# A change to a kernel

A Trainium2 kernel in Tile. Each change is traced through the code before it is run; then its result is given, and at the end why.

## The inputs

From the reference program:

~~~python
D_MODEL = 1024
BATCH = 1
SEQ = 1024
DEPTH = 1
N_MEM = 256
EPS = 1e-6
HEAD_DIM = 64
DIL_PATTERNS = ((128, 1), (512, 4), (2048, 16))
N_GROUPS = len(DIL_PATTERNS)
ATTN_SLOTS = 4
ATTN_HEADS = N_GROUPS * ATTN_SLOTS
ATTN_WIDTH = ATTN_HEADS * HEAD_DIM
ATTN_OUT = ATTN_SLOTS * HEAD_DIM
ROT_DIM = HEAD_DIM // 4
ROPE_THETA = 500000.0
CONV_WIDTH = 768
CONV_K = 3
MEM_HEADS = 4
MEM_HEAD_DIM = 128
MEM_WIDTH = MEM_HEADS * MEM_HEAD_DIM
N_BRANCH = 3
IN_SIZES = (ATTN_WIDTH, ATTN_WIDTH, ATTN_WIDTH, CONV_WIDTH, CONV_WIDTH, CONV_WIDTH,
            MEM_WIDTH, N_BRANCH * D_MODEL)
IN_COLS = sum(IN_SIZES)
IN_SPLITS = tuple(int(c) for c in np.cumsum(IN_SIZES)[:-1])
N_EXPERT_GROUPS = 4
EXPERTS_PER_GROUP = 8
N_EXPERTS = N_EXPERT_GROUPS * EXPERTS_PER_GROUP
TOP_K = 2
EXPERT_FF = 512
MOE_BLOCK = 256
kernel_name = 'hybrid_dilated_conv_mem_hmoe_block'
~~~

The reference program's inputs, by name, type and shape:

~~~text
x: float32 [1, 1024, 1024]
mem: float32 [1, 256, 1024]
positions: int32 [1, 1024]
g_mix: float32 [1, 1024]
g_mem: float32 [1, 1024]
w_in: float32 [1, 1024, 8192]
g_qn_attn: float32 [1, 64]
g_kn_attn: float32 [1, 64]
w_conv: float32 [1, 3, 768]
w_mem_kv: float32 [1, 1024, 1024]
g_qn_mem: float32 [1, 128]
g_kn_mem: float32 [1, 128]
w_proj_attn: float32 [1, 256, 1024]
w_proj_conv: float32 [1, 768, 1024]
w_proj_mem: float32 [1, 512, 1024]
w_out: float32 [1, 1024, 1024]
g_ffn: float32 [1, 1024]
w_router_group: float32 [1, 1024, 4]
b_router_group: float32 [1, 4]
w_router_expert: float32 [1, 1024, 32]
b_router_expert: float32 [1, 32]
w_gate: float32 [1, 32, 1024, 512]
w_up: float32 [1, 32, 1024, 512]
w_down: float32 [1, 32, 512, 1024]
~~~

## The kernel

This version passes the check below. Parts that the changes do not touch are left out, as marked.

~~~python
import math
from fractions import Fraction
from contextlib import ExitStack
import numpy as np
import concourse.bass as bass
import concourse.tile as tile
from concourse import mybir
from concourse.masks import make_identity
from concourse._compat import with_exitstack
F32 = mybir.dt.float32
F32R = mybir.dt.float32r
BF = mybir.dt.bfloat16
I32 = mybir.dt.int32
U32 = mybir.dt.uint32
AF = mybir.ActivationFunctionType
OP = mybir.AluOpType
AX = mybir.AxisListType
PSUM = bass.MemoryType.PSUM
DRAM = bass.MemoryType.DRAM
P = 128
S = 1024
D = 1024
NT = S // P
KT = D // P
# ... lines 25 to 32 left out
NE = 32
EFF = 512
CAP = 128
# ... lines 36 to 39 left out
class WStream:
    def __init__(self, nc, raw, hl, raw_bufs, hl_bufs):
        self.nc, self.raw, self.hl = nc, raw, hl
        self.raw_bufs, self.hl_bufs = raw_bufs, hl_bufs
        self.specs, self.raws, self.parts = [], {}, {}
        self.n_raw = self.n_split = self.n_done = 0
    def add(self, shape, loads):
        self.specs.append((shape, loads))
        return len(self.specs) - 1
# ... lines 49 to 52 left out
        t = self.raw.tile([P, 512], F32, name="wraw", tag="wraw")
        for lo, hi, sh, src in loads:
# ... lines 55 to 58 left out
        self.raws[i] = t[:, :n]
# ... lines 60 to 66 left out
        t = self.hl.tile([P, 2, 512], F32R, name="whl", tag="whl")
        self.nc.scalar.activation(t[:, 0, :n], r, AF.Copy)
        self.nc.vector.tensor_tensor(t[:, 1, :n], r, t[:, 0, :n].bitcast(F32), OP.subtract)
        self.parts[i] = t
# ... lines 71 to 76 left out
    def get(self, i):
        while self.n_split <= i:
            assert self.n_split < self.n_done + self.hl_bufs
            self._split()
        return self.parts[i]
    def done(self, i):
        assert i == self.n_done
        self.n_done += 1
        self.parts.pop(i)
        self.pump()
    def pump(self, k=1):
        while k > 0 and self.n_split < min(len(self.specs), self.n_done + self.hl_bufs):
            self._split()
            k -= 1
class Emit:
    def __init__(self):
        self.t = 0
        self.q = []
        self.hooks = []
    def later(self, n, fn):
        self.q.append((self.t + n, len(self.q), fn))
    def _due(self, all_=False):
        while True:
            for k, (t, _, fn) in enumerate(self.q):
                if all_ or t <= self.t:
                    self.q.pop(k)
# ... lines 103 to 112 left out
    def flush(self):
        while self.q:
# ... lines 115 to 117 left out
def tile_hybrid_block(ctx, tc, x, mem, positions, g_mix, g_mem, w_in, g_qn_attn, g_kn_attn,
                      w_conv, w_mem_kv, g_qn_mem, g_kn_mem, w_proj_attn, w_proj_conv,
                      w_proj_mem, w_out, g_ffn, w_rg, b_rg, w_re, b_re, w_gate, w_up, w_down,
                      out):
    nc = tc.nc
    ctx.enter_context(tc.manual_schedule())
# ... lines 124 to 128 left out
    w_gate, w_up, w_down = w_gate[0], w_up[0], w_down[0]
    const = ctx.enter_context(tc.tile_pool(name="const", bufs=1))
    small = ctx.enter_context(tc.tile_pool(name="small", bufs=3))
    bigA = ctx.enter_context(tc.tile_pool(name="bigA", bufs=4))
    bigB = ctx.enter_context(tc.tile_pool(name="bigB", bufs=4))
    r8 = ctx.enter_context(tc.tile_pool(name="r8", bufs=6))
    m8 = ctx.enter_context(tc.tile_pool(name="m8", bufs=2))
    mm = ctx.enter_context(tc.tile_pool(name="mm", bufs=4, space=PSUM))
    tr = ctx.enter_context(tc.tile_pool(name="tr", bufs=2, space=PSUM))
    sm = ctx.enter_context(tc.tile_pool(name="sm", bufs=2, space=PSUM))
    dram = ctx.enter_context(tc.tile_pool(name="dram", bufs=1, space=DRAM))
    stat_d = dram.tile([S, 3, 8], F32, name="stat_d")
    hbuf = dram.tile([S, D], F32, name="hbuf")
    ybuf = dram.tile([2 * S, D], F32, name="ybuf")
    kv_d = dram.tile([P, 2 * D], F32, name="kv_d")
    E = Emit()
    def a8(name, dt=F32):
        return bigA.tile([P, 2, 1024], dt, name=name, tag="a8")
# ... lines 147 to 150 left out
    def trb(name="trb"):
        return tr.tile([P, 512], F32, name=name, tag="tr")
    def smb(name="smb"):
        return sm.tile([P, 512], F32, name=name, tag="sm")
    def st(shape, name, dt=F32, bufs=None):
        return small.tile(shape, dt, name=name, tag=name, **({"bufs": bufs} if bufs else {}))
    def bc_rows(ap, n):
        return bass.AP(tensor=ap.tensor, offset=ap.offset, ap=[[0, P], [1, n]])
    def rsqrt(ss, n, inv_d):
        a = st([P, n], f"rq_a{n}")
        nc.vector.tensor_scalar(a, ss, inv_d, EPS, op0=OP.mult, op1=OP.add)
        y = st([P, n], f"rq_y{n}")
        nc.vector.tensor_scalar(y.bitcast(I32), a.bitcast(I32), -0.5, float(0x5F3759DF),
                                op0=OP.mult, op1=OP.add)
        t = st([P, n], f"rq_t{n}")
        for _ in range(3):
            nc.vector.scalar_tensor_tensor(t, y, -0.5, y, op0=OP.mult, op1=OP.mult)
            nc.vector.tensor_tensor(t, t, a, OP.mult)
            nc.vector.scalar_tensor_tensor(y, t, 1.5, y, op0=OP.add, op1=OP.mult)
        return y
    def mm3(ps, l, r, first, last):
        (lh, ll), (rh, rl) = l, r
        nc.tensor.matmul(ps, lhsT=lh, rhs=rh, start=first, stop=False)
        nc.tensor.matmul(ps, lhsT=lh, rhs=rl, start=False, stop=False)
        nc.tensor.matmul(ps, lhsT=ll, rhs=rh, start=False, stop=last)
    def split(hi, lo, src, g=None):
        if g is None:
            nc.scalar.activation(hi, src, AF.Copy)
            nc.vector.tensor_tensor(lo, src, hi.bitcast(F32), OP.subtract)
        else:
            nc.scalar.activation(hi, src, AF.Copy, scale=g)
            nc.vector.scalar_tensor_tensor(lo, src, g, hi.bitcast(F32), op0=OP.mult, op1=OP.subtract)
    ident = const.tile([P, P], F32, name="ident")
    make_identity(nc, ident)
    jp = const.tile([P, 256], F32, name="jp")
    nc.gpsimd.iota(jp, pattern=[[1, 256]], base=0, channel_multiplier=-1,
                   allow_small_or_imprecise_dtypes=True)
    wc = const.tile([P, 6, 3], F32, name="wc")
# ... lines 189 to 197 stand in the diff
    W = {}
    def plan_qkv(g):
        W["qk", g] = []
        for kt in range(KT):
            W["qk", g].append(ws.add([2, 256], [
                (0, 256, (256,), w_in_k[:, kt, C_Q + g * 256:C_Q + (g + 1) * 256]),
                (256, 512, (256,), w_in_k[:, kt, C_K + g * 256:C_K + (g + 1) * 256])]))
        W["v", g] = [blk(w_in_k, 2 * c, 2, C_V + g * 256, 256) for c in range(4)]
    def plan_proj(b, wp, nk):
        wpk = wp.rearrange("(k p) c -> p k c", p=P)
        W["proj", b] = []
# ... lines 209 to 212 left out
    def plan_conv():
        W["conv"] = []
        for j in range(6):
            W["conv"].append([ws.add([3, 128], [
                (0, 384, (3, 128),
                 w_in_k[:, kt, C_CONV:C_CONV + 2304].rearrange("p (s c) -> p s c", s=3)
                 [:, :, j * 128:(j + 1) * 128])]) for kt in range(KT)])
    def plan_wide(key, wk, c0):
        W[key] = [blk(wk, kt, 1, c0, 512) for kt in range(KT)]
# ... lines 222 to 239 left out
    hT = [r8.tile([P, 2, S], F32R, name=f"hT{k}", tag="r8") for k in range(6)]
    hT += [m8.tile([P, 2, S], F32R, name=f"hT{k}", tag="m8") for k in range(6, 8)]
    def hcols(kt, sl):
        return hT[kt][:, 0, sl], hT[kt][:, 1, sl]
    def head_norm(pool, ps, g_tile, bufs):
        sq = smb("sq")
        nc.scalar.activation(sq, ps, AF.Square)
        ss = st([P, 4], "ss4")
        nc.vector.tensor_reduce(ss, sq.rearrange("p (h d) -> p h d", d=MH), AX.X, OP.add)
        y = rsqrt(ss, 4, 1.0 / MH)
        qn = pool.tile([P, 4, MH], F32, name="mqn", tag="mqn", bufs=bufs)
        nc.vector.tensor_tensor(qn, ps.rearrange("p (h d) -> p h d", d=MH),
                                y[:, :, None].to_broadcast([P, 4, MH]), OP.mult)
        nc.gpsimd.tensor_tensor(qn, qn, g_tile[:, None, :].to_broadcast([P, 4, MH]), OP.mult)
        return qn
    def row_norm(rows, junk):
        n = len(rows)
        ss = st([P, n], f"ssr{n}")
        for i, r in enumerate(rows):
            nc.scalar.activation(junk, r, AF.Square, accum_out=ss[:, i:i + 1])
        y = rsqrt(ss, n, 1.0 / D)
        for i, r in enumerate(rows):
            nc.vector.tensor_scalar(r, r, y[:, i:i + 1], None, op0=OP.mult)
    xt = [a8("xt") for _ in range(4)]
# ... lines 264 to 269 left out
    ws.start()
    for i in range(4, NT):
        nc.gpsimd.dma_start(xrow[i], x[i * P:(i + 1) * P])
    gT = const.tile([P, 2, KT], F32, name="gT")
# ... lines 274 to 276 left out
    t0 = t0s.enter_context(tc.tile_pool(name="t0", bufs=1))
    junk = t0.tile([P, D], BF, name="junk")
# ... lines 279 to 282 left out
    memv = [m_.rearrange("p s (k m) -> p s k m", k=4) for m_ in memT]
# ... lines 284 to 286 left out
    for kp in range(4):
        p = trb()
        for b_ in range(2):
            for a in range(2):
                kt = 2 * kp + b_
                nc.tensor.transpose(p[:, (2 * b_ + a) * P:(2 * b_ + a + 1) * P],
                                    xm[:, a, kt * P:(kt + 1) * P], ident)
        for b_ in range(2):
            kt = 2 * kp + b_
            v_ = memv[kt // 4]
            split(v_[:, 0, kt % 4], v_[:, 1, kt % 4], p[:, b_ * 256:(b_ + 1) * 256],
                  gT[:, 1, kt:kt + 1])
    def mem_kv(key, m_):
        def u():
            ps = bank()
            for kt in range(KT):
                w = ws.get(W[key][kt])
                v_ = memv[kt // 4]
# ... lines 305 to 324 left out
        for kt in range(KT):
# ... lines 326 to 341 left out
    def rope_tables():
        with tc.tile_pool(name="rt", bufs=1) as rt:
# ... lines 344 to 353 left out
            def parts(unit, bits, n):
# ... lines 355 to 395 left out
    at = ExitStack()
# ... lines 397 to 402 left out
    nc.vector.tensor_scalar(mtmp, jp, 0.0, None, op0=OP.is_ge)
    nc.vector.scalar_tensor_tensor(maskI, jp, 128.0, mtmp, op0=OP.is_le, op1=OP.mult)
# ... lines 405 to 410 left out
    for m_ in (maskI, maskE, mask3):
# ... lines 412 to 416 left out
    def qk_chain(g, t, ps):
        dil = DILS[g]
        sq = smb("sq")
        nc.scalar.activation(sq, ps, AF.Square)
        ss = st([P, 8], "ss8")
# ... lines 422 to 437 left out
        def tp():
# ... lines 439 to 444 left out
            for c, dst in ((0, qT[g]), (1, kT[g])):
                for pr in range(2):
                    src = p[:, (2 * c + pr) * P:(2 * c + pr + 1) * P].rearrange(
# ... lines 448 to 477 left out
        for T in range(NT):
# ... lines 479 to 491 left out
    def softmax_unit(ps, nh, nk, mask, qt, h0, g):
        pt = atp.tile([P, 512], F32, name="pt", tag="pt", bufs=3)
        sg = statg[g]
        for h in range(nh):
            c = slice(h * nk, (h + 1) * nk)
            nc.vector.tensor_tensor_reduce(out=pt[:, c], in0=ps[h], in1=mask, scale=1.0,
                                           scalar=-3e38, op0=OP.add, op1=OP.max,
                                           accum_out=sg[:, qt, 0, h0 + h:h0 + h + 1])
        nb = st([P, 4], "nb")
        nc.vector.tensor_scalar(nb[:, :nh], sg[:, qt, 0, h0:h0 + nh], -0.125, None, op0=OP.mult)
        for h in range(nh):
            c = slice(h * nk, (h + 1) * nk)
            nc.scalar.activation(pt[:, c], pt[:, c], AF.Exp, bias=nb[:, h:h + 1], scale=0.125,
                                 accum_out=sg[:, qt, 1, h0 + h:h0 + h + 1])
# ... lines 506 to 648 left out
        nc.scalar.activation(ee, ee, AF.Exp, scale=0.125)
# ... lines 650 to 657 left out
        for hf in range(2):
# ... lines 659 to 679 left out
    def gate_mm(chunks, jj, o, last):
        pg = bank()
        for kt in range(KT):
# ... lines 683 to 690 left out
        for kt in range(nk):
# ... lines 692 to 700 left out
    def gate0(cb, jj, hf, o, last):
        if len(merged) <= cb:
            merged.append(a8("merged"))
        def u():
            pg = gate_mm(W["gate0"][cb], jj, o, last)
# ... lines 706 to 708 left out
    def proj0(cb, jj, hf, o, last):
        def u():
            pp = proj_mm([W["proj0"][cb]], 2, oT, jj, o, last)
            m_ = merged[cb][:, jj, o]
# ... lines 713 to 715 left out
    def project(b, nk, zT, tp_):
        for cb in range(4):
            gch, pch = W["proj", b][cb]
            for jj, hf, o, last in halves:
                def u(jj=jj, o=o, last=last):
                    pg = gate_mm(gch, jj, o, last)
# ... lines 722 to 724 left out
                    m_ = merged[cb][:, jj, o]
# ... lines 726 to 733 left out
    with tc.tile_pool(name="oT1p", bufs=1) as o1p:
        oT1 = o1p.tile([P, 2, S], F32R, name="oT1")
        with tc.tile_pool(name="ftp", bufs=1) as ftp:
# ... lines 737 to 745 left out
    with tc.tile_pool(name="zp", bufs=1) as zp:
        zT = [b8(f"zT{j}", F32R) for j in range(4)]
        zT += [zp.tile([P, 2, S], F32R, name=f"zT{j}", tag=f"zT{j}") for j in range(4, 6)]
        with tc.tile_pool(name="cvp", bufs=1) as cv:
# ... lines 750 to 752 left out
            for j in range(6):
                cxs = {}
                def cpart(s, hf, j=j):
                    ps = bank()
                    o = slice(hf * 512, (hf + 1) * 512)
                    for kt in range(KT):
                        w = ws.get(W["conv"][j][kt])
                        c = s * P
                        mm3(ps, (w[:, 0, c:c + P], w[:, 1, c:c + P]), hcols(kt, o),
                            kt == 0, kt == KT - 1)
                        if s == 1 and hf == 1:
                            ws.done(W["conv"][j][kt])
                    if s == 0:
                        cxs[hf] = cv.tile([P, 512], F32, name="cx", tag="cx", bufs=2)
                        nc.scalar.activation(cxs[hf], ps, AF.Copy)
                    elif s == 2:
                        nc.vector.tensor_tensor(up[:, 1 + hf * 512:1 + (hf + 1) * 512], ps, cxs[hf],
                                                OP.mult)
                    else:
                        y = cv.tile([P, 512], F32, name="yc", tag="cx", bufs=2)
                        nc.scalar.activation(y, up[:, hf * 512:hf * 512 + 512], AF.Copy,
                                             scale=wc[:, j, 0:1])
                        for kk in (1, 2):
                            nc.vector.scalar_tensor_tensor(y, up[:, hf * 512 + kk:hf * 512 + kk + 512],
# ... lines 777 to 779 left out
                        split(zT[j][:, 0, o], zT[j][:, 1, o], y)
                    ws.pump(2)
                for s in (0, 2, 1):
                    for hf in range(2):
                        E.unit(lambda s=s, hf=hf: cpart(s, hf))
        with tc.tile_pool(name="pjc", bufs=2) as pj:
            project(1, 6, zT, pj)
    mps = ExitStack()
    mp = mps.enter_context(tc.tile_pool(name="mp", bufs=1))
    kvs = mp.tile([P, 2 * D], F32, name="kvs")
    nc.gpsimd.dma_start(kvs, kv_d)
    kmT = kvs[:, 0:D].rearrange("p (h m) -> p h m", h=4)
    vm = kvs[:, D:2 * D].rearrange("p (k c) -> p k c", k=2)
    gqm = mp.tile([P, MH], F32, name="gqm")
    nc.gpsimd.dma_start(gqm, bc_rows(g_qn_mem, MH))
    mpt = mps.enter_context(tc.tile_pool(name="mpt", bufs=2))
    omT = [b8(f"omT{h}", F32R) for h in range(4)]
    mq, mP = {}, {}
    def mem_q(t):
        ps = bank()
        for kt in range(KT):
            w = ws.get(W["qm"][kt])
            mm3(ps, hcols(kt, slice(t * P, (t + 1) * P)), (w[:, 0], w[:, 1]), kt == 0, kt == KT - 1)
            if t == NT - 1:
                ws.done(W["qm"][kt])
        mq[t] = head_norm(mpt, ps, gqm, 2)
    def mem_s(t):
        qn = mq.pop(t)
        p = trb()
        for h in range(4):
            nc.tensor.transpose(p[:, h * P:(h + 1) * P], qn[:, h], ident)
        qm = mpt.tile([P, 4, P], F32, name="qm", tag="qm", bufs=1)
        nc.scalar.activation(qm, p.rearrange("p (h m) -> p h m", h=4), AF.Copy)
        for hp in range(2):
# ... lines 814 to 817 left out
            nb = st([P, 2], "mnb")
            nc.vector.tensor_reduce(nb, sps.rearrange("p (h m) -> p h m", h=2), AX.X, OP.max)
            nc.vector.tensor_scalar(nb, nb, -msc, None, op0=OP.mult)
            pt = mpt.tile([P, 512], F32, name="mpP", tag="mpP", bufs=3)
            dn = st([P, 2], "mdn")
            for h in range(2):
                nc.scalar.activation(pt[:, h * 256:(h + 1) * 256], sps[:, h * 256:(h + 1) * 256],
                                     AF.Exp, bias=nb[:, h:h + 1], scale=msc,
                                     accum_out=dn[:, h:h + 1])
            nc.vector.reciprocal(dn, dn)
            pv_ = pt.rearrange("p (h m) -> p h m", h=2)
            nc.gpsimd.tensor_tensor(pv_, pv_, dn[:, :, None].to_broadcast([P, 2, 256]), OP.mult)
            mP[t, hp] = pt
    def mem_pv(t):
        tok = slice(t * P, (t + 1) * P)
        for hp in range(2):
            pt = mP.pop((t, hp))
            p = trb()
            for c in range(4):
                nc.tensor.transpose(p[:, c * P:(c + 1) * P], pt[:, c * P:(c + 1) * P], ident)
            r_ = mpt.tile([P, 512], F32, name="mPT", tag="mPT", bufs=1)
            nc.scalar.activation(r_, p, AF.Copy)
            po = smb("po")
# ... lines 841 to 846 left out
            for h in range(2):
                o_ = omT[2 * hp + h]
                split(o_[:, 0, tok], o_[:, 1, tok], po[:, h * P:(h + 1) * P])
    for t in range(NT + 2):
        def u(t=t):
            if t < NT:
                mem_q(t)
            if 0 <= t - 2:
                mem_pv(t - 2)
            if 0 <= t - 1 < NT:
                mem_s(t - 1)
            ws.pump()
        E.unit(u)
    mps.close()
# ... lines 861 to 903 stand in the diff
            return self.parts[i]
        def done(self, i):
            assert i == self.n_done
            self.n_done += 1
# ... lines 908 to 937 stand in the diff
        nc.gpsimd.dma_start(gffn, bc_rows(g_ffn, D))
        def msplit(t):
            m_ = m8.tile([P, 2, KT, P], F32R, name="mt", tag="m8")
            for cb in range(4):
# ... lines 942 to 970 stand in the diff
        for hf in range(2):
            for t in range(NT):
                def u(t=t, hf=hf):
                    nxt = (hf, t + 1) if t + 1 < NT else (hf + 1, 0)
                    if nxt[0] < 2:
                        mts[nxt] = msplit(nxt[1])
                    xh = op_.tile([P, 512], F32, name="xh", tag="xh", bufs=2)
                    nc.gpsimd.dma_start(xh, x[t * P:(t + 1) * P, hf * 512:(hf + 1) * 512])
                    m_ = mts.pop((hf, t))
                    ps = bank()
                    for kt in range(KT):
                        w = ws.get(W["out", hf][kt])
                        mm3(ps, (m_[:, 0, kt], m_[:, 1, kt]), (w[:, 0], w[:, 1]),
                            kt == 0, kt == KT - 1)
                        if t == NT - 1:
# ... lines 986 to 1059 stand in the diff
        nc.tensor.matmul(ps[:, :256], lhsT=tri, rhs=M[:, 0].rearrange("p t e -> p (t e)"),
                         start=True, stop=False)
        for i in range(NT - 1):
            nc.tensor.matmul(rk[:, i + 1:], lhsT=ones,
                             rhs=M[:, 0, i][:, None, :].to_broadcast([P, NT - 1 - i, NE]),
                             start=False, stop=(i == NT - 2))
# ... lines 1066 to 1099 stand in the diff
        t1 = st([P, 8], "sl1")[:, :n]
        t2 = st([P, 8], "sl2")[:, :n]
# ... lines 1102 to 1112 stand in the diff
        T = lambda name, sh, dt=F32: op_.tile(sh, dt, name=name)
        cum = T("cum", [P, NE])
        cu2 = T("cu2", [P, NE])
        nc.vector.tensor_copy(cum, nx)
# ... lines 1117 to 1122 stand in the diff
        u_r = w_up.rearrange("e (p h a) f -> (e p h) (a f)", p=P, h=2)
        d_r = w_down.rearrange("e (p h a) d -> (e p h) (a d)", p=P, h=2)
        n_ovf = nc.values_load(toti[0:1, 0:1], min_val=0, max_val=15)
        with tc.For_i(0, n_ovf, 1):
            lt = T("o_lt", [P, NE])
            nc.vector.tensor_scalar(lt, cum, bt[:, 0:1], None, op0=OP.is_le)
            eb = T("o_eb", [P, 1])
            nc.vector.tensor_reduce(eb, lt, AX.X, OP.add)
            oh = T("o_oh", [P, NE])
            nc.vector.tensor_scalar(oh, iot[:, :NE], eb[:, 0:1], None, op0=OP.is_equal)
            nc.vector.tensor_tensor(lt, cum, nx, OP.subtract)
            nc.vector.tensor_tensor(lt, lt, oh, OP.mult)
            bs = T("o_bs", [P, 1])
            nc.vector.tensor_reduce(bs, lt, AX.X, OP.add)
            nc.vector.tensor_tensor(bs, bt, bs, OP.subtract)
            nc.vector.tensor_scalar(bs, bs, float(CAP), float(CAP), op0=OP.mult, op1=OP.add)
            pe_ = T("o_pe", [P, NT, NE])
            nc.vector.tensor_tensor(pe_, pos, oh[:, None, :].to_broadcast([P, NT, NE]), OP.mult)
            pc_ = T("o_pc", [P, NT])
            nc.vector.tensor_reduce(pc_, pe_, AX.X, OP.add)
            nc.vector.tensor_scalar(pc_, pc_, bs[:, 0:1], None, op0=OP.subtract)
            ps = smb("oslots")
            for i in range(NT):
                R = op_.tile([P, P], BF, name="o_R", tag="o_R", bufs=2)
                nc.vector.tensor_scalar(R, iob, pc_[:, i:i + 1], None, op0=OP.is_equal)
                nc.tensor.matmul(ps[:, 0:4], lhsT=R, rhs=aux[:, i], start=(i == 0), stop=(i == NT - 1))
            t1 = T("o_t1", [P, 1])
# ... lines 1150 to 1153 left out
            nc.vector.scalar_tensor_tensor(t1, sl[:, 1:2], float(P), t2, op0=OP.mult, op1=OP.add)
            nc.vector.tensor_tensor(t1, sl[:, 0:1], t1, OP.add)
            gi = T("o_gi", [P, 1], I32)
            nc.vector.tensor_copy(gi, t1)
            nc.vector.tensor_tensor(t2, sl[:, 3:4], eb, OP.not_equal)
            nc.vector.scalar_tensor_tensor(t1, t2, float(S), t1, op0=OP.mult, op1=OP.add)
            yi = T("o_yi", [P, 1], I32)
            nc.vector.tensor_copy(yi, t1)
            wi = T("o_wi", [P, 2], I32)
            wf = T("o_wf", [P, 1])
            nc.vector.scalar_tensor_tensor(wf, eb, float(P), pcol, op0=OP.mult, op1=OP.add)
# ... lines 1165 to 1182 stand in the diff
                    bounds_check=NE * P * 2 - 1, oob_is_err=False)
                return t.rearrange("p (a f) -> p a f", a=n)
            gu = []
            for src in (g_r, u_r):
                ps = bank()
                for h in range(2):
                    w = rows(src, h, 4)
                    for a in range(4):
                        nc.tensor.matmul(ps, lhsT=xT[:, 4 * h + a], rhs=w[:, a],
                                         start=(h == 0 and a == 0), stop=(h == 1 and a == 3))
                gu.append(ps)
            gs = T("o_gs", [P, EFF])
            nc.scalar.activation(gs, gu[0], AF.Silu)
            nc.vector.tensor_tensor(gs, gu[1], gs, OP.mult)
            p = trb()
            av = gs.rearrange("p (c a) -> p a c", a=4)
            for a in range(4):
                nc.tensor.transpose(p[:, a * P:(a + 1) * P], av[:, a], ident)
            aT = T("o_aT", [P, 4, P])
            nc.vector.tensor_copy(aT, p.rearrange("p (a c) -> p a c", a=4))
            py = [bank(), bank()]
            for h in range(2):
                w = rows(d_r, h, 2)
                for a in range(2):
                    for c in range(2):
                        nc.tensor.matmul(py[c], lhsT=aT[:, 2 * h + a], rhs=w[:, a, c * 512:(c + 1) * 512],
                                         start=(h == 0 and a == 0), stop=(h == 1 and a == 1))
            y = T("o_y", [P, D])
            for c in range(2):
                nc.vector.tensor_copy(y[:, c * 512:(c + 1) * 512], py[c])
            nc.gpsimd.indirect_dma_start(
                out=ybuf, out_offset=bass.IndirectOffsetOnAxis(ap=yi[:, 0:1], axis=0),
                in_=y, in_offset=None, bounds_check=2 * S - 1, oob_is_err=False)
            nc.vector.tensor_scalar(bt, bt, 1.0, None, op0=OP.add)
        ov.close()
    overflow()
# ... lines 1219 to 1229 stand in the diff
        for q in range(2):
            p = trb()
            for a in range(4):
                nc.tensor.transpose(p[:, a * P:(a + 1) * P], v[:, 4 * q + a], ident)
            pv = p.rearrange("p (a c) -> p a c", a=4)
            split(t[:, 0, 4 * q:4 * q + 4], t[:, 1, 4 * q:4 * q + 4], pv)
        XT[e] = t
    def proj_e(k, e):
        ps = bank()
        t = XT[e]
        for a in range(KT):
            ch = XW["gu"[k], e][a // 2]
            w = xs_.get(ch)
            c = slice((a % 2) * 512, (a % 2 + 1) * 512)
            mm3(ps, (t[:, 0, a], t[:, 1, a]), (w[:, 0, c], w[:, 1, c]), a == 0, a == KT - 1)
            if a % 2:
                xs_.done(ch)
        return ps
    def gate_e(e):
        ps = proj_e(0, e)
        G[e] = moe.tile([P, EFF], F32, name="gs", tag="gs")
        nc.scalar.activation(G[e], ps, AF.Silu)
    def up_e(e):
        ps = proj_e(1, e)
        ACT_[e] = moe.tile([P, EFF], F32, name="act", tag="act")
        nc.vector.tensor_tensor(ACT_[e], ps, G.pop(e), OP.mult)
        XT.pop(e)
    def actT_e(e):
        v = ACT_.pop(e).rearrange("p (c a) -> p a c", a=4)
# ... lines 1259 to 1288 stand in the diff
            actT_e(e - 1)
# ... lines 1290 to 1299 stand in the diff
    down_e(NE - 1)
    for t in range(NT):
        y2 = r8.tile([P, 2, D], F32, name="y2", tag="r8")
        nc.sync.dma_start(y2, ybuf.rearrange("(c t p) d -> t p c d", c=2, p=P)[t])
        o = x1[t // 2][:, t % 2]
        for c in range(2):
            nc.vector.scalar_tensor_tensor(o, y2[:, c], wts[:, c, t:t + 1], o, op0=OP.mult, op1=OP.add)
        nc.scalar.dma_start(out[t * P:(t + 1) * P], o)
_INS = ['x', 'mem', 'positions', 'g_mix', 'g_mem', 'w_in', 'g_qn_attn', 'g_kn_attn', 'w_conv',
        'w_mem_kv', 'g_qn_mem', 'g_kn_mem', 'w_proj_attn', 'w_proj_conv', 'w_proj_mem', 'w_out',
        'g_ffn', 'w_router_group', 'b_router_group', 'w_router_expert', 'b_router_expert',
        'w_gate', 'w_up', 'w_down']
_OUTS = [((1, S, D), 'float32')]
def kernel(**inputs):
# ... lines 1314 to 1318 left out
    for name in _INS:
        a = np.ascontiguousarray(inputs[name])
        arrays[f"in_{name}_dram"] = a
        args.append(nc.dram_tensor(f"in_{name}_dram", a.shape, mybir.dt.from_np(a.dtype),
                                   kind="ExternalInput").ap())
    for i, (shape, dtype) in enumerate(_OUTS):
        dt = mybir.dt.from_np(np.dtype(dtype))
        args.append(nc.dram_tensor(f"out_{i}_dram", shape, dt, kind="ExternalOutput").ap())
# ... lines 1327 to 1330 left out
~~~

## The check

Each version is built for the chip and then run in the instruction-level simulator with its race detector on. The run must end, and the outputs must be finite and agree with the reference within bounds. A version can fail by a data race, a semaphore race, a deadlock, NaN or inf, wrong values, a read of memory that it has not written, or a refusal by the build. The simulator fills memory that was never written with NaN and refuses most reads of bytes that still belong to an earlier tile. Tile gives a tile its slot at its first write; tiles of one tag take their slots in the order in which the code first writes them, while other ready work may be reordered; a deadlock over slots is found when the kernel is built.

## Change 1, to the kernel above

~~~diff
--- before.py
+++ after.py
@@ -189,9 +189,9 @@
     for kk in range(3):
         nc.gpsimd.dma_start(wc[:, :, kk], w_conv[0, kk].rearrange("(j p) -> p j", p=P))
     dense = ExitStack()
-    wraw = dense.enter_context(tc.tile_pool(name="wrawp", bufs=6))
+    wraw = dense.enter_context(tc.tile_pool(name="wrawp", bufs=5))
     whl = dense.enter_context(tc.tile_pool(name="whlp", bufs=8))
-    ws = WStream(nc, wraw, whl, 6, 8)
+    ws = WStream(nc, wraw, whl, 5, 8)
     w_in_k = w_in.rearrange("(k p) c -> p k c", p=P)
     def blk(wk, k0, nk, c0, ncol):
         return ws.add([nk, ncol], [(0, nk * ncol, (nk, ncol), wk[:, k0:k0 + nk, c0:c0 + ncol])])
@@ -861,43 +861,48 @@
     with tc.tile_pool(name="pjm", bufs=2) as pj:
         project(2, 4, omT, pj)
     post = ctx.enter_context(tc.tile_pool(name="post", bufs=1, side="right"))
-    gu_v = [w.rearrange("e (p a) f -> e p a f", a=8) for w in (w_gate, w_up)]
-    dn_v = w_down.rearrange("e (p a) d -> e p a d", a=4)
+    gu_v = [w.rearrange("e (p a) f -> e p (a f)", a=8) for w in (w_gate, w_up)]
+    dn_v = w_down.rearrange("e (p a) d -> e p (a d)", a=4)
     class XStream:
-        def __init__(self):
-            self.specs, self.raws, self.parts = [], {}, {}
-            self.n_raw = self.n_split = self.n_done = 0
+        def __init__(self, ahead, bufs):
+            self.n_ahead, self.bufs = ahead, bufs
+            self.specs, self.raws, self.chunks, self.parts = [], {}, [], {}
+            self.n_raw = self.n_rel = self.n_split = self.n_done = 0
         def add(self, kind, src):
             self.specs.append((kind, src))
             i = len(self.specs) - 1
-            return [2 * i, 2 * i + 1]
+            if kind == "dn":
+                return i
+            self.chunks += [(i, 0), (i, 1)]
+            return [len(self.chunks) - 2, len(self.chunks) - 1]
         def load(self):
             kind, src = self.specs[self.n_raw]
-            if kind == "gu":
-                t = r8.tile([P, 2, 1024], F32, name="xw", tag="r8")
-            else:
-                t = bigA.tile([P, 2, 1024], F32, name="xw", tag="a8")
-            nc.sync.dma_start(t.rearrange("p a f -> p (a f)"), src.rearrange("p a f -> p (a f)"))
+            pool, tag = (r8, "r8") if kind == "gu" else (bigA, "a8")
+            t = pool.tile([P, 2, 1024], F32, name="xw", tag=tag)
+            nc.sync.dma_start(t.rearrange("p a f -> p (a f)"), src)
             self.raws[self.n_raw] = t
             self.n_raw += 1
+        def ahead(self):
+            while self.n_raw < min(len(self.specs), self.n_rel + self.n_ahead):
+                self.load()
+        def piece(self, i):
+            while self.n_raw <= i:
+                self.load()
+            return self.raws[i]
+        def release(self, i):
+            self.raws.pop(i)
+            self.n_rel += 1
+            self.ahead()
         def split(self):
-            i = self.n_split
-            r, h = divmod(i, 2)
-            while self.n_raw <= r:
-                self.load()
-            src = self.raws[r][:, h]
+            r, h = self.chunks[self.n_split]
+            src = self.piece(r)[:, h]
             t = c8.tile([P, 2, 1024], F32R, name="xhl", tag="xhl")
             nc.scalar.activation(t[:, 0], src, AF.Copy)
             nc.vector.tensor_tensor(t[:, 1], src, t[:, 0].bitcast(F32), OP.subtract)
+            self.parts[self.n_split] = t
+            self.n_split += 1
             if h == 1:
-                self.raws.pop(r)
-            self.parts[i] = t
-            self.n_split += 1
-            self.ahead()
-        def ahead(self):
-            while (self.n_raw < len(self.specs)
-                   and self.n_raw < self.n_split // 2 + XRAW):
-                self.load()
+                self.release(r)
         def get(self, i):
             while self.n_split <= i:
                 self.split()
@@ -908,30 +913,33 @@
             self.parts.pop(i)
             self.pump()
         def pump(self):
-            if self.n_split < min(2 * len(self.specs), self.n_done + XHL):
+            if self.n_split < min(len(self.chunks), self.n_done + self.bufs):
                 self.split()
-    XRAW, XHL = 8, 5
-    xs_ = XStream()
+    XHL = 5
+    xs_ = XStream(10, XHL)
     XW = {}
     def plan_gu(k, e):
-        XW["gu"[k], e] = sum([xs_.add("gu", gu_v[k][e][:, 4 * i:4 * i + 4]) for i in range(2)], [])
+        XW["gu"[k], e] = sum([xs_.add("gu", gu_v[k][e][:, i * 2048:(i + 1) * 2048])
+                              for i in range(2)], [])
     def plan_dn(e):
-        XW["d", e] = sum([xs_.add("dn", dn_v[e][:, 2 * i:2 * i + 2]) for i in range(2)], [])
+        XW["d", e] = [xs_.add("dn", dn_v[e][:, i * 2048:(i + 1) * 2048]) for i in range(2)]
     for e in range(NE):
         plan_gu(0, e)
         if e:
             plan_dn(e - 1)
         plan_gu(1, e)
     plan_dn(NE - 1)
-    for _ in range(6):
-        xs_.load()
     wr = post.tile([P, KT, 36], F32, name="wr")
     nc.gpsimd.dma_start(wr[:, :, 0:4], w_rg[0].rearrange("(k p) c -> p k c", p=P))
     nc.gpsimd.dma_start(wr[:, :, 4:36], w_re[0].rearrange("(k p) c -> p k c", p=P))
+    gfT = post.tile([P, KT], F32, name="gfT")
+    nc.gpsimd.dma_start(gfT, g_ffn[0].rearrange("(k p) -> p k", p=P))
+    nc.gpsimd.tensor_tensor(wr, wr, gfT[:, :, None].to_broadcast([P, KT, 36]), OP.mult)
     br = post.tile([P, 36], F32, name="br")
     nc.gpsimd.dma_start(br[:, 0:4], bc_rows(b_rg, 4))
     nc.gpsimd.dma_start(br[:, 4:36], bc_rows(b_re, 32))
     lg = post.tile([P, NT, 36], F32, name="lg")
+    ssx = post.tile([P, NT, 2], F32, name="ssx")
     x1 = [b8("x1") for _ in range(4)]
     with tc.tile_pool(name="op", bufs=1) as op_:
         gffn = op_.tile([P, D], F32, name="gffn")
@@ -942,29 +950,38 @@
                 c = slice(2 * cb, 2 * cb + 2)
                 split(m_[:, 0, c], m_[:, 1, c], merged[cb][:, :, t * P:(t + 1) * P])
             return m_
-        def tail(t):
+        def tail(t, hf):
             xr = x1[t // 2][:, t % 2]
-            h2 = op_.tile([P, D], F32, name="h2", tag="h2")
-            ss = st([P, 1], "ss1")
-            nc.scalar.activation(h2, xr, AF.Square, accum_out=ss)
-            y = rsqrt(ss, 1, 1.0 / D)
-            nc.vector.scalar_tensor_tensor(h2, xr, y[:, 0:1], gffn, op0=OP.mult, op1=OP.mult)
-            nc.gpsimd.dma_start(hbuf[t * P:(t + 1) * P], h2)
+            o = slice(hf * 512, (hf + 1) * 512)
+            sq = smb("sq")
+            nc.scalar.activation(sq, xr[:, o], AF.Square, accum_out=ssx[:, t, hf:hf + 1])
+            y = None
+            if hf == 1:
+                ss = st([P, 1], "ss1")
+                nc.vector.tensor_tensor(ss, ssx[:, t, 0:1], ssx[:, t, 1:2], OP.add)
+                y = rsqrt(ss, 1, 1.0 / D)
+                h2 = op_.tile([P, D], F32, name="h2", tag="h2", bufs=2)
+                nc.scalar.activation(h2, xr, AF.Copy, scale=y[:, 0:1])
+                nc.gpsimd.tensor_tensor(h2, h2, gffn, OP.mult)
+                nc.gpsimd.dma_start(hbuf[t * P:(t + 1) * P], h2)
             def tp():
-                h2T = op_.tile([P, KT, P], F32, name="h2T", tag="h2T")
-                for q in range(2):
-                    p = trb()
-                    for a in range(4):
-                        nc.tensor.transpose(p[:, a * P:(a + 1) * P],
-                                            h2[:, (4 * q + a) * P:(4 * q + a + 1) * P], ident)
-                    nc.scalar.activation(h2T[:, 4 * q:4 * q + 4], p.rearrange("p (a c) -> p a c", a=4),
-                                         AF.Copy)
+                xT = op_.tile([P, 512], F32, name="x1T", tag="x1T")
+                p = trb()
+                for a in range(4):
+                    nc.tensor.transpose(p[:, a * P:(a + 1) * P],
+                                        xr[:, hf * 512 + a * P:hf * 512 + (a + 1) * P], ident)
+                nc.scalar.activation(xT, p, AF.Copy)
                 def lgt():
                     ps = smb("lgp")
-                    for kt in range(KT):
-                        nc.tensor.matmul(ps[:, :36], lhsT=h2T[:, kt], rhs=wr[:, kt],
-                                         start=(kt == 0), stop=(kt == KT - 1))
-                    nc.vector.tensor_tensor(lg[:, t], ps[:, :36], br, OP.add)
+                    for a in range(4):
+                        nc.tensor.matmul(ps[:, :36], lhsT=xT[:, a * P:(a + 1) * P],
+                                         rhs=wr[:, 4 * hf + a], start=(a == 0), stop=(a == 3))
+                    if hf == 0:
+                        nc.vector.tensor_copy(lg[:, t], ps[:, :36])
+                    else:
+                        nc.vector.tensor_tensor(lg[:, t], ps[:, :36], lg[:, t], OP.add)
+                        nc.vector.scalar_tensor_tensor(lg[:, t], lg[:, t], y[:, 0:1], br,
+                                                       op0=OP.mult, op1=OP.add)
                 E.later(1, lgt)
             E.later(1, tp)
         mts = {(0, 0): msplit(0)}
@@ -986,74 +1003,76 @@
                             ws.done(W["out", hf][kt])
                     nc.vector.tensor_tensor(x1[t // 2][:, t % 2, hf * 512:(hf + 1) * 512], ps, xh,
                                             OP.add)
-                    if hf == 1:
-                        tail(t)
-                    ws.pump(1)
+                    tail(t, hf)
+                    ws.pump()
+                    if (hf, t) == (0, 1):
+                        for _ in range(6):
+                            xs_.load()
                 E.unit(u)
+        xs_.ahead()
         E.flush()
     dense.close()
     post2 = ctx.enter_context(tc.tile_pool(name="post2", bufs=1, side="right"))
-    iot = post.tile([P, P], F32, name="iot")
+    iot = post2.tile([P, P], F32, name="iot")
     nc.gpsimd.iota(iot, pattern=[[1, P]], base=0, channel_multiplier=0,
                    allow_small_or_imprecise_dtypes=True)
-    iob = post.tile([P, P], BF, name="iob")
-    nc.vector.tensor_copy(iob, iot)
-    tri = post.tile([P, P], BF, name="tri")
-    nc.vector.tensor_scalar(tri, jp[:, :P], 0.0, None, op0=OP.is_gt)
-    ones = post.tile([P, P], BF, name="ones")
-    nc.vector.memset(ones, 1.0)
-    pcol = post.tile([P, 1], F32, name="pcol")
-    nc.vector.tensor_scalar(pcol, jp[:, 0:1], -1.0, None, op0=OP.mult)
-    aux = post.tile([P, NT, 4], BF, name="aux")
-    nc.vector.tensor_copy(aux[:, :, 0], pcol.to_broadcast([P, NT]))
-    nc.vector.tensor_copy(aux[:, :, 1], iot[:, :NT])
-    nc.vector.memset(aux[:, :, 2], 1.0)
+    iob = post2.tile([P, P], BF, name="iob")
+    nc.gpsimd.tensor_copy(iob, iot)
+    tri = post2.tile([P, P], BF, name="tri")
+    nc.gpsimd.tensor_scalar(tri, jp[:, :P], 0.0, None, op0=OP.is_gt)
+    ones = post2.tile([P, P], BF, name="ones")
+    nc.gpsimd.memset(ones, 1.0)
+    pcol = post2.tile([P, 1], F32, name="pcol")
+    nc.gpsimd.tensor_scalar(pcol, jp[:, 0:1], -1.0, None, op0=OP.mult)
+    aux = post2.tile([P, NT, 4], BF, name="aux")
+    nc.gpsimd.tensor_copy(aux[:, :, 0], pcol.to_broadcast([P, NT]))
+    nc.gpsimd.tensor_copy(aux[:, :, 1], iot[:, :NT])
+    nc.gpsimd.memset(aux[:, :, 2], 1.0)
     xe = [post2.tile([P, D], F32, name=f"xe{i}") for i in range(2)]
     for t_ in xe:
         nc.gpsimd.memset(t_, 0.0)
-    wts = post.tile([P, 2, NT], F32, name="wts")
-    pos = post.tile([P, NT, NE], F32, name="pos")
-    nx = post.tile([P, NE], F32, name="nx")
-    toti = post.tile([P, 1], I32, name="toti")
-    def routing():
+    wts = post2.tile([P, 2, NT], F32, name="wts")
+    pos = post2.tile([P, NT, NE], F32, name="pos")
+    nx = post2.tile([P, NE], F32, name="nx")
+    toti = post2.tile([P, 1], I32, name="toti")
+    idx = post2.tile([P, NE], I32, name="idx")
+    yrow = post2.tile([P, NE], I32, name="yrow")
+    def routing(rp):
         T = lambda name, sh, dt=F32: rp.tile(sh, dt, name=name)
+        b4 = [P, NT, 4]
         gmx = T("gmx", [P, NT])
         nc.vector.tensor_reduce(gmx, lg[:, :, 0:4], AX.X, OP.max)
-        gd = T("gd", [P, NT, 4])
-        nc.vector.tensor_tensor(gd, lg[:, :, 0:4], gmx[:, :, None].to_broadcast([P, NT, 4]), OP.subtract)
-        ge = T("ge", [P, NT, 4])
+        gd = T("gd", b4)
+        nc.vector.tensor_tensor(gd, lg[:, :, 0:4], gmx[:, :, None].to_broadcast(b4), OP.subtract)
+        ge = T("ge", b4)
         nc.scalar.activation(ge, gd, AF.Exp)
-        pg = T("pg", [P, NT])
-        nc.vector.tensor_reduce(pg, ge, AX.X, OP.add)
-        nc.vector.reciprocal(pg, pg)
-        oh = T("oh", [P, NT, 4])
+        oh = T("oh", b4)
         nc.vector.tensor_scalar(oh, gd, 0.0, None, op0=OP.is_ge)
-        free = T("free", [P, NT])
-        nc.vector.tensor_scalar(free, oh[:, :, 0], -1.0, 1.0, op0=OP.mult, op1=OP.add)
+        seen = T("seen", [P, NT])
         for g in range(1, 4):
-            nc.vector.tensor_tensor(oh[:, :, g], oh[:, :, g], free, OP.mult)
+            prev = oh[:, :, 0] if g == 1 else seen
+            nc.vector.tensor_tensor(oh[:, :, g], oh[:, :, g], prev, OP.is_gt)
             if g < 3:
-                nc.vector.tensor_tensor(free, free, oh[:, :, g], OP.subtract)
-        pen = T("pen", [P, NT, 4])
+                nc.vector.tensor_tensor(seen, prev, oh[:, :, g], OP.max)
+        pen = T("pen", b4)
         nc.vector.tensor_scalar(pen, oh, -1.0, -NEG, op0=OP.add, op1=OP.mult)
-        em = T("em", [P, NT, NE])
-        for t in range(NT):
-            v_ = em[:, t].rearrange("p (g e) -> p g e", g=4)
-            s_ = lg[:, t, 4:36].rearrange("p (g e) -> p g e", g=4)
-            nc.vector.tensor_tensor(v_, s_, oh[:, t][:, :, None].to_broadcast([P, 4, 8]), OP.mult)
-            nc.vector.tensor_tensor(v_, v_, pen[:, t][:, :, None].to_broadcast([P, 4, 8]), OP.add)
+        em = T("em", [P, NT, 4, 8])
+        b48 = [P, NT, 4, 8]
+        nc.vector.tensor_tensor(em, lg[:, :, 4:36].rearrange("p t (g e) -> p t g e", g=4),
+                                oh[:, :, :, None].to_broadcast(b48), OP.mult)
+        nc.vector.tensor_tensor(em, em, pen[:, :, :, None].to_broadcast(b48), OP.add)
         m8_ = T("m8v", [P, NT, 8])
         i8 = T("i8", [P, NT, 8], U32)
         for t in range(NT):
-            nc.vector.max(m8_[:, t], em[:, t])
-            nc.vector.max_index(i8[:, t], m8_[:, t], em[:, t])
+            et = em[:, t].rearrange("p g e -> p (g e)")
+            nc.vector.max(m8_[:, t], et)
+            nc.vector.max_index(i8[:, t], m8_[:, t], et)
         idf = T("idf", [P, NT, 2])
         nc.vector.tensor_copy(idf, i8[:, :, 0:2])
-        nc.vector.tensor_copy(aux[:, :, 3], idf[:, :, 0])
         M = T("Mh", [P, 2, NT, NE], BF)
         for c in range(2):
-            for t in range(NT):
-                nc.vector.tensor_scalar(M[:, c, t], iot[:, :NE], idf[:, t, c:c + 1], None, op0=OP.is_equal)
+            nc.vector.tensor_tensor(M[:, c], iot[:, None, :NE].to_broadcast([P, NT, NE]),
+                                    idf[:, :, c][:, :, None].to_broadcast([P, NT, NE]), OP.is_equal)
         nc.vector.tensor_tensor(M[:, 0], M[:, 0], M[:, 1], OP.add)
         ps = smb("rank")
         rk = ps[:, :256].rearrange("p (t e) -> p t e", e=NE)
@@ -1066,34 +1085,36 @@
         pc = smb("count")
         for i in range(NT):
             nc.tensor.matmul(pc[:, :NE], lhsT=ones, rhs=M[:, 0, i], start=(i == 0), stop=(i == NT - 1))
-        nc.vector.memset(nx, 0.0)
-        for m_ in range(1, S // CAP):
-            nc.vector.scalar_tensor_tensor(nx, pc[:, :NE], float(CAP * m_), nx, op0=OP.is_gt, op1=OP.add)
-        tot = T("tot", [P, 1])
-        nc.vector.tensor_reduce(tot, nx, AX.X, OP.add)
-        nc.vector.tensor_copy(toti, tot)
+        nc.vector.tensor_copy(aux[:, :, 3], idf[:, :, 0])
         nc.vector.scalar_tensor_tensor(pos, rk, 1.0, M[:, 0], op0=OP.add, op1=OP.mult)
         nc.vector.tensor_scalar(pos, pos, -1.0, None, op0=OP.add)
-        e2 = T("e2", [P, NT])
-        nc.vector.tensor_tensor(e2, m8_[:, :, 1], m8_[:, :, 0], OP.subtract)
-        nc.scalar.activation(e2, e2, AF.Exp)
-        rs = T("rs", [P, NT])
-        nc.vector.tensor_scalar(rs, e2, 1.0, None, op0=OP.add)
-        nc.vector.reciprocal(rs, rs)
-        nc.vector.tensor_tensor(wts[:, 0], pg, rs, OP.mult)
-        nc.vector.tensor_tensor(wts[:, 1], wts[:, 0], e2, OP.mult)
-    with tc.tile_pool(name="rp", bufs=1) as rp:
-        routing()
-    idx = post.tile([P, NE], I32, name="idx")
-    yrow = post.tile([P, NE], I32, name="yrow")
-    def slots(e0, n):
+        def rest():
+            nc.vector.memset(nx, 0.0)
+            for m_ in range(1, S // CAP):
+                nc.vector.scalar_tensor_tensor(nx, pc[:, :NE], float(CAP * m_), nx, op0=OP.is_gt,
+                                               op1=OP.add)
+            tot = T("tot", [P, 1])
+            nc.vector.tensor_reduce(tot, nx, AX.X, OP.add)
+            nc.vector.tensor_copy(toti, tot)
+            pg = T("pg", [P, NT])
+            nc.vector.tensor_reduce(pg, ge, AX.X, OP.add)
+            nc.vector.reciprocal(pg, pg)
+            e2 = T("e2", [P, NT])
+            nc.vector.tensor_tensor(e2, m8_[:, :, 1], m8_[:, :, 0], OP.subtract)
+            nc.scalar.activation(e2, e2, AF.Exp)
+            rs = T("rs", [P, NT])
+            nc.vector.tensor_scalar(rs, e2, 1.0, None, op0=OP.add)
+            nc.vector.reciprocal(rs, rs)
+            nc.vector.tensor_tensor(wts[:, 0], pg, rs, OP.mult)
+            nc.vector.tensor_tensor(wts[:, 1], wts[:, 0], e2, OP.mult)
+        return rest
+    def slots(pool, e0, n, engs):
         ps = smb("slots")
         for e in range(e0, e0 + n):
             o = (e - e0) * 4
             for i in range(NT):
-                R = moe.tile([P, P], BF, name="R", tag="R", bufs=4)
-                eng = nc.vector if i % 2 else nc.gpsimd
-                eng.tensor_scalar(R, iob, pos[:, i, e:e + 1], None, op0=OP.is_equal)
+                R = pool.tile([P, P], BF, name="R", tag="R", bufs=4)
+                engs[i % len(engs)].tensor_scalar(R, iob, pos[:, i, e:e + 1], None, op0=OP.is_equal)
                 nc.tensor.matmul(ps[:, o:o + 4], lhsT=R, rhs=aux[:, i], start=(i == 0),
                                  stop=(i == NT - 1))
         v = ps[:, :4 * n].rearrange("p (e c) -> p e c", c=4)
@@ -1102,11 +1123,22 @@
         es = slice(e0, e0 + n)
         nc.vector.tensor_scalar(t2, v[:, :, 2], -BIG, BIG, op0=OP.mult, op1=OP.add)
         nc.vector.scalar_tensor_tensor(t1, v[:, :, 1], float(P), t2, op0=OP.mult, op1=OP.add)
-        nc.vector.tensor_tensor(t1, v[:, :, 0], t1, OP.add)
-        nc.vector.tensor_copy(idx[:, es], t1)
+        nc.vector.tensor_tensor(idx[:, es], v[:, :, 0], t1, OP.add)
         nc.vector.tensor_tensor(t2, v[:, :, 3], iot[:, es], OP.not_equal)
         nc.vector.scalar_tensor_tensor(t1, t2, float(S), t1, op0=OP.mult, op1=OP.add)
-        nc.vector.tensor_copy(yrow[:, es], t1)
+        nc.vector.tensor_tensor(yrow[:, es], v[:, :, 0], t1, OP.add)
+    def gather(e):
+        nc.gpsimd.indirect_dma_start(
+            out=xe[e % 2], out_offset=None, in_=hbuf,
+            in_offset=bass.IndirectOffsetOnAxis(ap=idx[:, e:e + 1], axis=0),
+            bounds_check=S - 1, oob_is_err=False)
+    with tc.tile_pool(name="rp", bufs=1) as rp:
+        rest = routing(rp)
+        slots(rp, 0, 1, (nc.vector, nc.vector, nc.gpsimd))
+        gather(0)
+        rest()
+        slots(rp, 1, 1, (nc.vector, nc.gpsimd))
+        gather(1)
     def overflow():
         ov = ExitStack()
         op_ = ov.enter_context(tc.tile_pool(name="ovf", bufs=1))
@@ -1117,6 +1149,8 @@
         for k_ in (1, 2, 4, 8, 16):
             nc.vector.tensor_copy(cu2, cum)
             nc.vector.tensor_tensor(cum[:, k_:], cu2[:, k_:], cu2[:, :NE - k_], OP.add)
+        xo = T("o_xe", [P, D])
+        nc.gpsimd.memset(xo, 0.0)
         bt = T("bt", [P, 1])
         nc.vector.memset(bt, 0.0)
         g_r = w_gate.rearrange("e (p h a) f -> (e p h) (a f)", p=P, h=2)
@@ -1165,18 +1199,18 @@
             for h in range(2):
                 nc.vector.tensor_scalar(wi[:, h:h + 1], wf, 2.0, float(h), op0=OP.mult, op1=OP.add)
             nc.gpsimd.indirect_dma_start(
-                out=xe[0], out_offset=None, in_=hbuf,
+                out=xo, out_offset=None, in_=hbuf,
                 in_offset=bass.IndirectOffsetOnAxis(ap=gi[:, 0:1], axis=0),
                 bounds_check=S - 1, oob_is_err=False)
             xT = T("o_xT", [P, KT, P])
-            v = xe[0].rearrange("p (c a) -> p a c", a=KT)
+            v = xo.rearrange("p (c a) -> p a c", a=KT)
             for q in range(2):
                 p = trb()
                 for a in range(4):
                     nc.tensor.transpose(p[:, a * P:(a + 1) * P], v[:, 4 * q + a], ident)
                 nc.vector.tensor_copy(xT[:, 4 * q:4 * q + 4], p.rearrange("p (a c) -> p a c", a=4))
             def rows(src, h, n):
-                t = op_.tile([P, 2048], F32, name="o_w", tag="o_w", bufs=2)
+                t = m8.tile([P, 2048], F32, name="o_w", tag="m8")
                 nc.gpsimd.indirect_dma_start(
                     out=t, out_offset=None, in_=src,
                     in_offset=bass.IndirectOffsetOnAxis(ap=wi[:, h:h + 1], axis=0),
@@ -1219,11 +1253,6 @@
     c8 = ctx.enter_context(tc.tile_pool(name="c8", bufs=XHL))
     moe = ctx.enter_context(tc.tile_pool(name="moe", bufs=1))
     XT, G, ACT_, AT = {}, {}, {}, {}
-    def gather(e):
-        nc.gpsimd.indirect_dma_start(
-            out=xe[e % 2], out_offset=None, in_=hbuf,
-            in_offset=bass.IndirectOffsetOnAxis(ap=idx[:, e:e + 1], axis=0),
-            bounds_check=S - 1, oob_is_err=False)
     def xeT(e):
         v = xe[e % 2].rearrange("p (c a) -> p a c", a=KT)
         t = m8.tile([P, 2, KT, P], F32R, name="xT", tag="m8")
@@ -1259,30 +1288,27 @@
         p = trb()
         for a in range(4):
             nc.tensor.transpose(p[:, a * P:(a + 1) * P], v[:, a], ident)
-        t = moe.tile([P, 2, 4, P], F32R, name="aT", tag="aT")
-        split(t[:, 0], t[:, 1], p.rearrange("p (a c) -> p a c", a=4))
+        t = moe.tile([P, 4, P], F32, name="aT", tag="aT")
+        nc.scalar.activation(t, p.rearrange("p (a c) -> p a c", a=4), AF.Copy)
         AT[e] = t
     def down_e(e):
         t = AT.pop(e)
         ps = [bank(), bank()]
-        for a in range(4):
-            ch = XW["d", e][a]
-            w = xs_.get(ch)
-            for h in range(2):
-                c = slice(h * 512, (h + 1) * 512)
-                mm3(ps[h], (t[:, 0, a], t[:, 1, a]), (w[:, 0, c], w[:, 1, c]), a == 0, a == 3)
-            xs_.done(ch)
-        y = moe.tile([P, D], F32, name="ye", tag="ye")
+        for i in range(2):
+            pc_ = XW["d", e][i]
+            w = xs_.piece(pc_)
+            for a in range(2):
+                for h in range(2):
+                    nc.tensor.matmul(ps[h], lhsT=t[:, 2 * i + a], rhs=w[:, a, h * 512:(h + 1) * 512],
+                                     start=(i == 0 and a == 0), stop=(i == 1 and a == 1))
+            xs_.release(pc_)
+        y = moe.tile([P, D], F32, name="ye", tag="ye", bufs=2)
         for h in range(2):
             nc.scalar.activation(y[:, h * 512:(h + 1) * 512], ps[h], AF.Copy)
         nc.gpsimd.indirect_dma_start(
             out=ybuf, out_offset=bass.IndirectOffsetOnAxis(ap=yrow[:, e:e + 1], axis=0),
             in_=y, in_offset=None, bounds_check=2 * S - 1, oob_is_err=False)
-    slots(0, 2)
-    gather(0)
-    gather(1)
     xeT(0)
-    nxt_slot = 2
     for e in range(NE):
         gate_e(e)
         if e:
@@ -1290,10 +1316,8 @@
             down_e(e - 1)
         if e + 1 < NE:
             xeT(e + 1)
-        if nxt_slot < NE and nxt_slot <= e + 4:
-            slots(nxt_slot, 2)
-            nxt_slot += 2
         if e + 2 < NE:
+            slots(moe, e + 2, 1, (nc.gpsimd, nc.vector))
             gather(e + 2)
         up_e(e)
     actT_e(NE - 1)
~~~

### Trace

1. The diff's hunks, in order.
 - `wrawp` goes from 6 to 5 slots, and `WStream` gets 5.
 - `XStream` now counts pieces (8 KiB, tag "r8" or "a8") separately from split chunks. It gains `piece` and `release`, with `n_ahead` = 10.
 - `gfT` is folded into `wr`, and `ssx` is new.
 - `tail` runs per half: `sq` and `lgp` in "sm", `x1T`, and `h2` with 2 slots.
 - Six loads move to unit (0, 1), and `xs_.ahead()` runs before `E.flush()`.
 - Constants move to `post2`, several now computed on gpsimd. `routing` is batched and returns `rest`.
 - `slots` takes a pool and engines and writes `idx` and `yrow` directly. `gather` moves ahead of `overflow`.
 - `overflow` uses `xo`, and its weights take tag "m8".
 - `down_e` multiplies plain F32 pieces, and `aT` is F32.

2. `wrawp`: the pool and the count passed to `WStream` both change to 5, and `whlp` stays at 8 in both places. The body of the raw loader is left out, but it receives the same number as the pool, so count and slots agree.

3. The piece order comes from the plan loop. For e=0, `plan_gu(0, 0)` adds pieces 0 and 1, no down is added, and `plan_gu(1, 0)` adds 2 and 3. For e=1, gate is 4 and 5, `plan_dn(0)` is 6 and 7, and up is 8 and 9. Pieces 0 to 5, 8 and 9 are therefore "gu", and 6 and 7 are "dn". Chunks exist only for "gu", so each `XW["gu"[k], e]` holds four chunk numbers, matching `[a // 2]` for a in 0..7. `XW["d", e]` holds two piece numbers, matching `range(2)` in `down_e`. The indexing is consistent.

4. Loads run by hand. At (hf, t) = (0, 1) the six `xs_.load()` calls write pieces 0 to 5 into tag "r8". The pool is `tile_pool(name="r8", bufs=6)`, formerly held by `hT0`..`hT5`. Their readers, ending with `project(2, 4, omT, pj)`, are emitted earlier, so all six slots can be taken. No split happens here: `ws.pump()` concerns the dense stream, not `xs_`. Now n_raw=6 and n_rel=0.

5. After the unit loop, `xs_.ahead()` runs `while self.n_raw < min(len(self.specs), self.n_rel + self.n_ahead)`, that is, up to 0 + 10. It writes pieces 6, 7, 8 and 9. Pieces 6 and 7 take "a8" slots. The four `merged` tiles have their last `msplit` at unit (1, 6), which prepares (1, 7), so those slots come free. Pieces 8 and 9 are the seventh and eighth "r8" tiles in a pool of six, with none of 0 to 5 released.

6. Question: does anything release piece 0 before the code reaches a point that needs piece 8's DMA out of the way? Releases come from `split` at h == 1 or from `down_e`. `split` is called only by `get` and `pump`, reached through `proj_e`'s `xs_.get(ch)` and `xs_.done(ch)`. The first is `gate_e(0)` in the expert loop. Piece 0's only readers, the activation Copy and the subtract in `split`, stand there.

7. Between steps 5 and 6 stands `overflow()`, with `n_ovf = nc.values_load(...)` and `with tc.For_i(0, n_ovf, 1):`. The loop is a control-flow boundary whose back edge synchronises all engines. The `nc.sync.dma_start` for piece 8 lies before it; the splits of piece 0, on ScalarE and VectorE, lie after it. The DMA cannot get an "r8" slot until piece 0 is read, and those reads cannot be placed until the code before the loop is, because `tc.manual_schedule()` (line 123) keeps the written order on each engine. That is a cycle. Reordering other ready work does not break it: `tc.manual_schedule()` keeps piece 8's DMA before the loop and piece 0's readers after it.

8. Could the old numbers have had the same cycle? Formerly six loads preceded the loop and `ahead` ran only from `split`. After the second split the limit was 1 + 8 = 9, so piece 8 was requested only after both halves of piece 0 had been read. The cycle is new. Could another "r8" holder give a slot? `y2` is the only other later user, and it comes at the end. The two m8-tagged `hT` tiles live in another pool. No slot appears.

9. Routing. `is_gt` for g=1 gives 1 only where oh1=1 and oh0=0; `seen` then carries the max, so the first winner alone survives. In "sm", `rank` and `count` hold both slots. `slots(rp, 0, ...)` takes `rank`'s slot after the `pos` read; `rest()` reads `count` before `slots(rp, 1, ...)` needs a slot. No cycle there.

10. `slots` arithmetic: t1 = 128·tile + t2, idx = v0 + t1, then t1 gains 1024 where the first expert differs, and yrow = v0 + t1. The old sums are preserved. `aux[:, :, 3]` is written in `routing` before any `slots` matmul. The new gpsimd compute operations name only SBUF operands (`jp`, `iot`, `h2`, `gffn`, `wr` and others); the Trainium skill's PSUM page bars GpSimd only from PSUM.

11. `tail`: half 0 writes raw logits to `lg[:, t]`, half 1 adds its own, scales by `y` and adds `br`. `ssx` columns 0 and 1 are both written before their sum. Folding g into `wr` gives the same product. `sq` is 512 F32, one 2 KiB bank by the Trainium skill's PSUM page. `xo` gets a memset before its masked gather, and `xe` likewise. `gather(e + 2)` overwrites `xe[e % 2]` after `xeT(e)` was emitted. `down_e`'s start and stop flags cover four matmuls per bank, with a separate bank for each half.

12. Weighing: values, indices and operands in the rest hold. The r8 requests made by `xs_.ahead()` exceed six slots by two, before a loop that stands in front of every release, on every schedule. The forecast is a deadlock over slots, expected when the kernel is built.

Verdict before the run: it deadlocks (chance of passing: 10 in 100).

### Result

The version deadlocked.

~~~text
DeadlockException: Deadlock detected!
Tile xw_9772 (needed by I-9773, InstDMACopy from kernel.py::882) is waiting for a slot of tag 'r8' of pool 'r8' (bufs=6); all of that tag's slots are held by xw_8827, xw_8829, xw_8831, xw_8833, xw_8835, xw_8837.
If the tiles on a line above must be live at the same time, raise bufs= for their tag or give some of them another tag.
  line 1351, in kernel: with _tile.TileContext(nc) as tc:
~~~

## Trying a fix

Steps 5 to 7 found it: xw_9772 is piece 8, and xw_8827 to xw_8837 are pieces 0 to 5 in the six 'r8' slots. A repair must make `ahead` count slots per tag; then the depth of 10 and the early call can stay.

~~~diff
--- before.py
+++ after.py
@@ -885,4 +885,8 @@
         def ahead(self):
             while self.n_raw < min(len(self.specs), self.n_rel + self.n_ahead):
+                kind = self.specs[self.n_raw][0]
+                live = sum(self.specs[r][0] == kind for r in self.raws)
+                if live >= (6 if kind == "gu" else 4):
+                    break
                 self.load()
         def piece(self, i):
~~~

The early call now writes pieces 6 and 7 into "a8" and stops at piece 8. Later calls resume after `release` has popped a piece whose readers are already emitted. `piece` stays uncapped, but the pieces ahead of a needed one leave slots free. The main risk is a fault that this deadlock hid, in the space totals, the "m8" tiles inside the overflow loop, or the unsplit `down_e`; the slot cycle itself should be gone. Chance of passing: 80 in 100.

The patched version passed the check.

The run confirms that, with the per-tag cap in `ahead`, the slot cycle is gone and no second fault shows; the patched version was not run on a chip. The patch cures the fault for the check. It gives up requesting pieces 8 and 9 before the loop, and later lookahead where a tag is full. "A repair must make `ahead` count slots per tag" is too strong: stopping the early call at eight pieces also keeps those requests within the slots. Behind the loop its `ahead` could still ask for more "r8" pieces than there are slots.

## Why change 1 failed

The deciding rule is the message's: a tile waits until its tag has a free slot. Before the change, `self.n_split // 2 + XRAW` protected these lines, since `ahead` ran only from `split` and asked for piece 8 after both halves of piece 0 had been read. The message names the tag and the holders, not what blocks their readers; that the loop blocks them is likely, since `tc.manual_schedule()` keeps each engine's written order across the loop.

On a chip. The build stops while the instructions are being ordered, so no program exists and nothing reaches a chip.

The trace in hindsight. Steps 5 to 7 decided it, and the count of requests against slots in them holds. Step 8's account of the old limit also recounts correctly.

The patched version keeps the routing, `slots`, `tail`, `xo` and F32 `down_e` code, so the doubts closed in steps 9 to 11 hold in the simulator. Step 2 rested partly on the left-out raw loader; the pass agrees with it. Step 7's loop as the blocker is not in the message. The pass does not test it alone, because the cap keeps the requests made by `ahead` within the slots behind the loop as well as in front of it.

To carry over. When a change moves prefetches ahead of a dynamic loop, count the tiles of each tag requested before the loop against `bufs`, and find where the first of them is read and released. If that release lies behind the loop and `tc.manual_schedule()` keeps the written order, the requests in front must fit the slots.
